# Gated trunk layer: two attention branches, long convolution, merge, output projection

A Trainium2 kernel in Tile, and a series of changes to it. Each change is traced through the code, then its result is given.

The kernel walks over `UNITS`, a list of 128 × 2048 weight tiles. `nc.sync` streams each tile into `raw` (three slots), and `nc.scalar` and `nc.vector` split it into high and low parts in `hl` (four slots). `mm_unit` multiplies the parts into four PSUM `acc` slots, and generators in `EV` evacuate the accumulators from the next unit on, in pieces separated by `yield`. The units before `i_conv` read the activations `xg`, scaled only by `norm_g`, so `ev_gate` multiplies by `rstd` afterwards; later units read the normalised `hT`, the projection units `BHL` and the output units `yHL`. Side work such as `t_strips`, `t_norm` and `t_hidden` advances by `step` between or after the halves of a unit; waits follow from the traced reads and writes and from the slots of each tag.

## The inputs

The reference program's inputs, by name, type and shape:

~~~text
x: float32 [1, 256, 2048]
norm_g: float32 [1, 2048]
final_g: float32 [2048]
w_in: float32 [1, 2048, 24576]
merge_b: float32 [1, 3, 2048]
rel_bias: float32 [32, 32]
hy_conv: float32 [1, 3, 3072]
hy_w1: float32 [1, 33, 64]
hy_b1: float32 [1, 64]
hy_freq: float32 [1, 2, 64]
hy_w2: float32 [1, 64, 64]
hy_b2: float32 [1, 64]
hy_w3: float32 [1, 64, 4096]
hy_skip: float32 [1, 2, 1024]
diff_lam: float32 [1, 4, 64]
diff_g: float32 [1, 128]
w_proj: float32 [1, 3, 1024, 2048]
w_out: float32 [1, 2048, 2048]
~~~

## The kernel

This version passes the check below. Parts that the changes do not touch are left out, as marked.

~~~python
import math
from contextlib import ExitStack
import numpy as np
import concourse.bass as bass
import concourse.tile as tile
from concourse import mybir
from concourse._compat import with_exitstack
F32 = mybir.dt.float32
F32R = mybir.dt.float32r
AF = mybir.ActivationFunctionType
OP = mybir.AluOpType
S = 256
D = 2048
KT = 16
BW = 1024
HEADS = 8
NEG = 1e30
EPS = 1e-6
PSUM = bass.MemoryType.PSUM
DRAM = bass.MemoryType.DRAM
TWO_PI = 2.0 * math.pi
MAGIC = 12582912.0
# ... lines 23 to 25 left out
PI_CLAMP = 3.1415925
# ... lines 27 to 31 left out
    def a(kind, cols, n, src="w_in", **k):
        nk = 2048 // n
        for t in range(KT // nk):
            units.append(dict(kind=kind, lay="a", cols=cols, n=n, nk=nk, t=t, src=src,
                              last=(t == KT // nk - 1), **k))
# ... lines 37 to 66 left out
UNITS = _plan()
NU = len(UNITS)
NS = 4
def _stream(w_in, w_proj, w_out):
    ws = np.empty((NU, 128, 2048), w_in.dtype)
    wi = w_in.reshape(KT, 128, -1)
    wo = w_out.reshape(KT, 128, -1)
    wp = w_proj.reshape(3, 8, 128, D)
    for q in range(NS):
        dst = ws[q].reshape(128, NS, 4, 128)
        for j in range(NS):
            c = UNITS[j]["c"]
            dst[:, j] = wi[4 * q:4 * q + 4, :, c:c + 128].transpose(1, 0, 2)
    for i, u in enumerate(UNITS):
        if i < NS:
            continue
        if u["lay"] == "b":
            ws[i].reshape(128, KT, 128)[:] = wi[:, :, u["c"]:u["c"] + 128].transpose(1, 0, 2)
        elif u["lay"] == "a":
            src = wi if u["src"] == "w_in" else wo
            dst = ws[i].reshape(128, u["nk"], u["n"])
            for j, c in enumerate(u["cols"]):
                dst[:, :, 128 * j:128 * j + 128] = \
                    src[u["t"] * u["nk"]:(u["t"] + 1) * u["nk"], :, c:c + 128].transpose(1, 0, 2)
        else:
            dst = ws[i].reshape(128, 2, 8, 128)
            for j in range(2):
                c = (2 * u["dp"] + j) * 128
                dst[:, j] = wp[u["n"], :, :, c:c + 128].transpose(1, 0, 2)
    return ws
def _order():
    return np.concatenate([np.arange(0, S, 2), np.arange(1, S, 2)])
def _bucket(rel):
    rel = np.asarray(rel)
    nb, me = 16, 8
    n = np.abs(rel)
    nf = np.maximum(n, 1).astype(np.float64)
    large = me + np.floor(np.log(nf / me) / math.log(1024 / me) * (nb - me) + 1e-9).astype(np.int64)
    large = np.minimum(large, nb - 1)
    return (rel > 0) * nb + np.where(n < me, n, large)
def _constants():
    c = {}
    m = np.arange(256) - 127
    d = np.clip(np.concatenate([2 * m - 1, 2 * m, 2 * m + 1]), -255, 255)
    oh = np.zeros((35, 768), np.float32)
    oh[_bucket(d), np.arange(768)] = -1.0
    oh[32] = np.where(np.abs(d) <= 64, 0.0, NEG)
    oh[33] = np.where(d % 4 == 0, 0.0, NEG)
    oh[34] = np.where(d % 16 == 0, 0.0, NEG)
    c["onehot"] = oh
    ind = np.zeros((3, 32), np.float32)
    for g in range(3):
        ind[g, 8 * g:8 * g + 8] = 1.0
    c["tabl"] = ind
    i = np.arange(128)[:, None].astype(np.float64)
    w = 2 * np.pi * (np.arange(128)[None] + 0.5) / 512
    mats = [np.cos(w * 2 * i), np.sin(w * 2 * i), np.cos(w * (2 * i + 1)), np.sin(w * (2 * i + 1))]
    c["dft"] = np.stack([x for x in mats], 1).astype(np.float32)
    c["idft"] = np.stack([x.T / 256.0 for x in mats], 1).astype(np.float32)
    L = S
    t = np.linspace(0.0, 1.0, L)[:, None]
    wv = 2.0 * math.pi * np.arange(L)[:, None] / L
    fb = np.linspace(1e-4, 15, 16)[None]
    z = np.concatenate([t, np.cos(fb * wv), -np.sin(fb * wv)], -1)
    c["zT"] = np.ascontiguousarray(z[_order()].T).astype(np.float32)
    deltas = np.abs(np.linspace(math.log(1e-2) / 1.5, math.log(1e-2) / 0.3, BW))[None]
    decay = np.exp(-t * deltas)[_order()]
    c["decay"] = np.ascontiguousarray(
        decay.reshape(2, 128, 4, 256).transpose(2, 1, 0, 3)).astype(np.float32)
    c["ident"] = np.eye(128, dtype=np.float32)
    return c
@with_exitstack
def trunk_kernel(ctx: ExitStack, tc: tile.TileContext, A, out, dbg=None):
    nc = tc.nc
    ctx.enter_context(tc.manual_schedule())
    base = ctx.enter_context(tc.tile_pool(name="base", bufs=1))
    psum = ctx.enter_context(tc.tile_pool(name="psum", bufs=1, space=PSUM))
    dram = ctx.enter_context(tc.tile_pool(name="dram", bufs=1, space=DRAM))
    phase = {}
    raw, hl, acc_of = {}, {}, {}
    def load(i):
        if i < NU:
            raw[i] = base.tile([128, 2048], F32, name=f"raw{i}", tag="raw", bufs=3)
            n = 2 if i < NS else 1
            for h in range(n):
                c = slice(2048 // n * h, 2048 // n * (h + 1))
                nc.sync.dma_start(raw[i][:, c], A["ws"][i][:, c])
    def split_part(i, h, c):
        if (i, h) not in hl:
            hl[i, h] = base.tile([128, 2, 1024], F32R, name=f"hl{i}_{h}", tag="hl", bufs=4)
        t = hl[i, h][:, :, c]
        src = raw[i][:, 1024 * h:1024 * h + 1024][:, c]
        nc.scalar.copy(t[:, 0], src)
        nc.vector.tensor_tensor(t[:, 1], src, t[:, 0].bitcast(F32), op=OP.subtract)
    def split_half(i, h):
        if i < NU:
            split_part(i, h, slice(0, 1024))
    def k1(name):
        return base.tile([128, 256], F32, name=name, tag="k1", bufs=8)
    def slab(name, shape, dt=F32):
        return base.tile(shape, dt, name=name, tag="slab", bufs=14)
    def k4(name, shape, dt=F32):
        return phase["ab"].tile(shape, dt, name=name, tag="k4", bufs=6)
    ab_ctx = ExitStack()
    phase["ab"] = ab_ctx.enter_context(tc.tile_pool(name="ab", bufs=1))
    ones = base.tile([128, 128], F32, name="ones")
    nc.vector.memset(ones, 1.0)
    eps = base.tile([128, 1], F32, name="eps")
    nc.vector.memset(eps, EPS)
    warm = base.tile([128, 1], F32, name="warm")
    norm_g = base.tile([128, KT], F32, name="norm_g")
    nc.scalar.dma_start(norm_g, A["norm_g"])
    raw[0] = base.tile([128, 2048], F32, name="raw0", tag="raw", bufs=3)
    xt = [k4(f"xt{c}", [128, 4, 256]) for c in range(4)]
    def load_x(c, k0=0, k1=4, eng=nc.sync):
        eng.dma_start(xt[c][:, k0:k1], A["xT"][:, 4 * c + k0:4 * c + k1, :])
    for j in range(2):
        load_x(0, 2 * j, 2 * j + 2, nc.scalar)
        c = slice(512 * j, 512 * j + 512)
        nc.sync.dma_start(raw[0][:, c], A["ws"][0][:, c])
    nc.sync.dma_start(raw[0][:, 1024:2048], A["ws"][0][:, 1024:2048])
    for i in (1, 2):
        load_x(i)
        load(i)
    load_x(3)
    nc.scalar.activation(warm, eps, AF.Sqrt)
    def const(name, shape, tag=None):
        if tag:
            t = base.tile(shape, F32, name=name, tag="k1", bufs=8)
        else:
            t = base.tile(shape, F32, name=name)
        return t
    ident = const("ident", [128, 128])
    oh = slab("oh", [35, 768])
    tabl = const("tabl", [35, 32])
    wps = psum.tile([128, 128], F32, name="wps", tag="pa")
    for j in range(16):
        nc.tensor.matmul(wps, ones, ones, start=j == 0, stop=j == 15)
    ps_strip = psum.tile([32, 2, 512], F32, name="ps_strip", tag="pb")
    def strip_products():
        for j in range(2):
            nc.tensor.matmul(ps_strip[:, j, 0:384], tabl, oh[:, 384 * j:384 * j + 384],
                             start=True, stop=True)
    w1 = const("w1", [33, 128], tag="k1")
    zT = const("zT", [33, 256], tag="k1")
    fparam = const("fparam", [128, 4])
    w2 = const("w2", [64, 128], tag="k1")
    dft = slab("dft", [128, 4, 128])
    idft = const("idft", [128, 4, 128])
    convw = const("convw", [128, 24, 3])
    merge_b = const("merge_b", [128, 48])
    diff_g = const("diff_g", [128, 1])
    def load_consts():
        for name, t in (("ident", ident), ("onehot", oh), ("tabl", tabl), ("w1", w1), ("zT", zT),
                        ("fparam", fparam), ("w2", w2), ("dft", dft), ("idft", idft), ("convw", convw),
                        ("merge_b", merge_b), ("diff_g", diff_g)):
            nc.sync.dma_start(t, A[name])
    convraw = []
    for j in range(2):
        t = base.tile([128, 260], F32, name=f"convraw{j}")
        nc.vector.memset(t[:, 0:1], 0.0)
        nc.vector.memset(t[:, 258:260], 0.0)
        convraw.append(t)
    xg = [slab(f"xg{j}", [128, 2, 512], F32R) for j in range(8)]
    def split_x(k):
        g = norm_g[:, k:k + 1]
        o = xg[k // 2][:, k % 2]
        x = xt[k // 4][:, k % 4]
        nc.scalar.activation(o[:, 0:256], x, AF.Copy, scale=g)
        nc.vector.scalar_tensor_tensor(o[:, 256:512], x, g, o[:, 0:256].bitcast(F32),
                                       op0=OP.mult, op1=OP.subtract)
    split_x(0)
    split_part(0, 0, slice(0, 512))
    for k in (1, 2, 3):
        split_x(k)
    split_part(0, 0, slice(512, 1024))
    split_half(0, 1)
    hT = base.tile([128, KT, 512], F32R, name="hT")
    rstd = base.tile([128, 256], F32, name="rstd")
    sq = base.tile([128, 2, 2], F32, name="sq")
    tok = {}
    def stats_load(j):
        tok[j] = k4(f"tok{j}", [128, 1024])
        nc.sync.dma_start(tok[j], A["x"][j // 2][:, 1024 * (j % 2):1024 * (j % 2) + 1024])
    def stats_square(j):
        nc.scalar.activation(tok[j], tok[j], AF.Square, accum_out=sq[:, j // 2, j % 2:j % 2 + 1])
    def stats_rstd():
        tot = base.tile([128, 2], F32, name="tot")
        nc.vector.tensor_tensor(tot, sq[:, :, 0], sq[:, :, 1], op=OP.add)
        pst = psum.tile([128, 256], F32, name="pst", tag="pa")
        for m in range(2):
            nc.tensor.transpose(pst[:, 128 * m:128 * m + 128], tot[:, m:m + 1].to_broadcast([128, 128]), ident)
        std = k1("std")
        nc.scalar.activation(std, pst, AF.Sqrt, scale=1.0 / D, bias=eps)
        nc.vector.reciprocal(rstd, std)
    def t_norm():
        t = {}
        for c in range(10):
# ... lines 265 to 271 left out
            if c < 8:
                t[c] = k4(f"hf{c}", [128, 2, 256])
                for k in range(2):
                    nc.vector.scalar_tensor_tensor(t[c][:, k], xt[c // 2][:, 2 * (c % 2) + k],
                                                   norm_g[:, 2 * c + k:2 * c + k + 1], rstd,
                                                   op0=OP.mult, op1=OP.mult)
            yield
    strips = dram.tile([32, 3, 256], F32, name="strips")
    def t_strips():
        st = k4("strip_sb", [32, 2, 384])
        nc.scalar.copy(st, ps_strip[:, :, 0:384])
        nc.gpsimd.dma_start(strips.rearrange("h s m -> h (s m)"), st.rearrange("h a m -> h (a m)"))
        yield
    hidHL = base.tile([128, 256], F32R, name="hidHL")
    dftHL = base.tile([128, 2, 4, 128], F32R, name="dftHL")
    idftHL = base.tile([128, 2, 4, 128], F32R, name="idftHL")
    def sine(ps, j, name):
        arg = k1(name + "a")
        nc.vector.tensor_scalar(arg, ps, fparam[:, 2 * j:2 * j + 1], fparam[:, 2 * j + 1:2 * j + 2],
                                op0=OP.add, op1=OP.mult)
        kk = k1(name + "k")
        nc.vector.tensor_scalar(kk, arg, 1.0 / TWO_PI, MAGIC, op0=OP.mult, op1=OP.add)
        nc.vector.tensor_scalar(kk, kk, MAGIC, None, op0=OP.subtract)
        for cst in (_C1, _C2, _C3):
            nc.vector.scalar_tensor_tensor(arg, kk, -cst, arg, op0=OP.mult, op1=OP.add)
        nc.vector.tensor_scalar(arg, arg, PI_CLAMP, -PI_CLAMP, op0=OP.min, op1=OP.max)
        yield
        o = k1(name + "s")
        nc.scalar.activation(o, arg, AF.Sin)
        return o
    def t_hidden():
        ps = psum.tile([128, 256], F32, name="ps_h1", tag="pb")
        nc.tensor.matmul(ps, w1, zT, start=True, stop=True)
        h1 = yield from sine(ps, 0, "h1")
        yield
        ps = psum.tile([128, 256], F32, name="ps_h2", tag="pb")
        nc.tensor.matmul(ps, w2, h1[0:64], start=True, stop=True)
        h2 = yield from sine(ps, 1, "h2")
        nc.scalar.copy(hidHL, h2)
        nc.vector.tensor_tensor(hidHL[64:128], h2[64:128], hidHL[64:128].bitcast(F32), op=OP.subtract)
        yield
        nc.scalar.copy(dftHL[:, 0], dft)
        nc.vector.tensor_tensor(dftHL[:, 1], dft, dftHL[:, 0].bitcast(F32), op=OP.subtract)
        nc.scalar.copy(idftHL[:, 0], idft)
        nc.vector.tensor_tensor(idftHL[:, 1], idft, idftHL[:, 0].bitcast(F32), op=OP.subtract)
        yield
    def mm3(o, lh, ll, rh, rl, start, stop):
        nc.tensor.matmul(o, lh, rh, start=start, stop=False)
        nc.tensor.matmul(o, lh, rl, start=False, stop=False)
        nc.tensor.matmul(o, ll, rh, start=False, stop=stop)
    def split2(x, nm):
        hi = slab(nm + "hi", [128, 2, 2, 256], F32R)
        lo = slab(nm + "lo", [128, 2, 2, 256], F32R)
        nc.scalar.copy(hi, x)
        nc.vector.tensor_tensor(lo, x, hi.bitcast(F32), op=OP.subtract)
        return hi, lo
    def forward(xh, xl, zname):
        ps = psum.tile([128, 2, 2, 256], F32, name="ps_f" + zname, tag="pb")
        for par in range(2):
            for f in range(2):
                mm3(ps[:, par, f], dftHL[:, 0, 2 * par + f], dftHL[:, 1, 2 * par + f],
                    xh(par, f), xl(par, f), True, True)
        ev = phase["ab"].tile([128, 2, 256], F32, name="ev" + zname, tag="ev", bufs=1)
        nc.scalar.copy(ev, ps[:, 0])
        z = k4(zname, [128, 2, 2, 256])
        nc.vector.tensor_tensor(z[:, :, 0], ev, ps[:, 1], op=OP.add)
        nc.vector.tensor_tensor(z[:, :, 1], ev, ps[:, 1], op=OP.subtract)
        return z
    decay = {}
    G = {}
    def filt_load(qd, o):
        w3 = k4(f"w3_{qd}_{o}", [128, 2, 256])
        nc.gpsimd.dma_start(w3, A["w3"][qd, o])
        sk = k1(f"sk{qd}_{o}")
        nc.gpsimd.dma_start(sk[0:1], A["skip"][o:o + 1, 256 * qd:256 * qd + 256])
        if o == 0:
            dc = phase["ab"].tile([128, 2, 256], F32, name=f"dc{qd}", tag="dc", bufs=1)
            nc.gpsimd.dma_start(dc, A["decay"][qd])
            decay[qd] = dc
        return w3, sk
    def t_filter(qd, o):
# ... lines 353 to 362 left out
        ps = psum.tile([128, 2, 2, 256], F32, name=f"ps_ef{qd}_{o}", tag="pb")
# ... lines 364 to 376 left out
    U = {}
    def spectra(z, g, nm):
        p1 = z
        p2 = k4("p2" + nm, [128, 2, 2, 256])
        nc.vector.tensor_tensor(p2, z, g[:, ::-1], op=OP.mult)
        nc.vector.tensor_tensor(p1, z, g, op=OP.mult)
        yield
        nc.vector.tensor_tensor(p1[:, 0], p1[:, 0], p1[:, 1], op=OP.subtract)
        nc.vector.tensor_tensor(p1[:, 1], p2[:, 0], p2[:, 1], op=OP.add)
        nc.vector.tensor_tensor(p2[:, 0], p1[:, :, 0], p1[:, :, 1], op=OP.add)
        nc.vector.tensor_tensor(p2[:, 1], p1[:, :, 0], p1[:, :, 1], op=OP.subtract)
        yield
        return p2
    def t_hyena(qd):
        yield
        ps = psum.tile([128, 2, 2, 256], F32, name=f"ps_t{qd}", tag="pb")
# ... lines 393 to 400 left out
        x1 = phase["ab"].tile([128, 2, 256], F32, name=f"x1_{qd}", tag="x1", bufs=1)
# ... lines 402 to 408 left out
        ps = psum.tile([128, 2, 256], F32, name=f"ps_i{qd}", tag="pb")
# ... lines 410 to 423 left out
        ps = psum.tile([128, 2, 256], F32, name=f"ps_o{qd}", tag="pb")
# ... lines 425 to 433 left out
    QK, V = {}, {}
# ... lines 435 to 437 left out
    ABIAS = {}
    def load_abias(h):
        t = phase["ab"].tile([128, 6, 128], F32, name=f"ab{h}", tag="ab", bufs=2)
        nc.gpsimd.dma_start(t[:, 0:3], toeplitz(h, 0, 3))
        nc.gpsimd.dma_start(t[:, 3:5], toeplitz(8 + h, 1, 2, 8 * 768))
        ABIAS[h] = t
    def t_attn_a(h):
# ... lines 445 to 447 left out
        lg = psum.tile([128, 2, 512], F32, name=f"lg{h}", tag="pa")
# ... lines 449 to 453 left out
        P = k4(f"P{h}", [128, 2, 512])
        mx = base.tile([128, 2], F32, name=f"mx{h}", tag="mx", bufs=2)
        sm = base.tile([128, 2], F32, name=f"sm{h}", tag="sm", bufs=2)
# ... lines 457 to 468 left out
        rc = base.tile([128, 2], F32, name=f"rc{h}", tag="rc", bufs=2)
# ... lines 470 to 475 left out
        pt = psum.tile([128, 8, 128], F32, name=f"pt{h}", tag="pa")
# ... lines 477 to 489 left out
        av = psum.tile([128, 2, 128], F32, name=f"av{h}", tag="pa")
# ... lines 491 to 500 left out
    CBIAS = {}
    def load_cbias(h):
        t = phase["c"].tile([128, 3, 128], F32, name=f"cb{h}", tag="cb", bufs=2)
        nc.gpsimd.dma_start(t, toeplitz(24 + h, 0, 3))
        CBIAS[h] = t
    nlam = base.tile([128, 1], F32, name="nlam")
    def lam_init():
# ... lines 508 to 514 left out
        e = base.tile([128, 2], F32, name="lam_e")
# ... lines 516 to 519 left out
    def t_attn_c(h):
        qk, v, cb = QK["c", h], V["c", h // 4], CBIAS[h]
        v0 = 128 * (h % 4)
        lg = psum.tile([128, 2, 2, 256], F32, name=f"clg{h}", tag="pa")
# ... lines 524 to 528 left out
        P = phase["c"].tile([128, 2, 2, 256], F32, name=f"cP{h}", tag="cP", bufs=1)
        mx = base.tile([128, 4], F32, name=f"cmx{h}", tag="cmx", bufs=2)
        sm = base.tile([128, 4], F32, name=f"csm{h}", tag="csm", bufs=2)
# ... lines 532 to 540 left out
        rc = base.tile([128, 2, 2], F32, name=f"crc{h}", tag="crc", bufs=2)
# ... lines 542 to 550 left out
        pt = psum.tile([128, 2, 256], F32, name=f"cpt{h}", tag="pa")
# ... lines 552 to 555 left out
        PT = phase["c"].tile([128, 2, 2, 256], F32R, name=f"cPT{h}", tag="cPT", bufs=1)
# ... lines 557 to 559 left out
        av = psum.tile([128, 2, 128], F32, name=f"cav{h}", tag="pa")
# ... lines 561 to 566 left out
    CO = {}
    def t_cnorm():
        co = CO["o"]
        ms = base.tile([128, 16], F32, name="ms")
        ps = psum.tile([128, 16], F32, name="ps_ms", tag="pb")
        prev = None
        for hp in range(5):
# ... lines 574 to 578 left out
            if hp < 4:
                prev = phase["c"].tile([128, 2, 256], F32, name=f"csq{hp}", tag="qkc", bufs=3)
# ... lines 581 to 586 left out
        for j in range(2):
            pb = psum.tile([128, 8, 128], F32, name=f"ps_bc{j}", tag="pb")
# ... lines 589 to 592 left out
            cj = co[:, 4 * j:4 * j + 4].rearrange("p h i -> p (h i)")
            nc.vector.scalar_tensor_tensor(b, cj, diff_g, b, op0=OP.mult, op1=OP.mult)
            nc.vector.tensor_tensor(b, pb.rearrange("p c i -> p (c i)"), b, op=OP.mult)
            yield
    BHL = {}
    def t_bsplit(n, alloc):
        tiles = []
        for j in range(4):
            t = alloc(f"bhl{n}_{j}", [128, 2, 512], F32R)
            src = br[n][j // 2][:, 2 * (j % 2):2 * (j % 2) + 2]
            nc.scalar.copy(t[:, :, 0:256], src)
            nc.vector.tensor_tensor(t[:, :, 256:512], src, t[:, :, 0:256].bitcast(F32), op=OP.subtract)
            tiles.append(t)
            BHL[n] = tiles
            yield
    def slab2(name, shape, dt=F32):
        return phase["n"].tile(shape, dt, name=name, tag="slab2", bufs=6)
# ... lines 610 to 616 left out
    def new_acc(i, j=0):
        t = psum.tile([128, 512], F32, name=f"acc{i}_{j}", tag="acc", bufs=4)
        return t
    def mm_unit(i, h, ms=(0, 1)):
        u = UNITS[i]
        t = hl[i, h]
        if i < NS:
            for j in (2 * h, 2 * h + 1):
                if i == 0:
                    acc_of[j] = new_acc(j)
                acc = acc_of[j]
                for k in range(4):
                    c = slice(512 * (j % 2) + 128 * k, 512 * (j % 2) + 128 * k + 128)
                    m = xg[2 * i + k // 2][:, k % 2]
                    nc.tensor.matmul(acc, t[:, 0, c], m, start=i == 0 and k == 0, stop=False)
                    nc.tensor.matmul(acc[:, 0:256], t[:, 1, c], m[:, 0:256],
                                     start=False, stop=i == NS - 1 and k == 3)
        elif u["lay"] in "bp":
            if u["lay"] == "p":
                acc = acc_of[i, h] = new_acc(i, h)
                ks, first, last = range(8), True, True
            else:
                if h == 0:
                    acc_of[i] = new_acc(i)
                acc = acc_of[i]
                ks, first, last = range(8 * h, 8 * h + 8), h == 0, h == 1
            for j, kt in enumerate(ks):
                if u["lay"] == "p":
                    m = BHL[u["n"]][kt // 2][:, kt % 2]
                elif i < i_conv:
                    m = xg[kt // 2][:, kt % 2]
                else:
                    m = hT[:, kt]
                nc.tensor.matmul(acc, t[:, 0, 128 * j:128 * j + 128], m,
                                 start=first and j == 0, stop=False)
                nc.tensor.matmul(acc[:, 0:256], t[:, 1, 128 * j:128 * j + 128], m[:, 0:256],
                                 start=False, stop=last and j == 7)
        else:
            n, nk = u["n"], u["nk"]
            if u["t"] == 0 and h == 0 and 0 in ms:
                acc_a["cur"] = [new_acc(i, m) for m in range(2)]
            acc = acc_a["cur"]
            for j in range(nk // 2):
                kt = u["t"] * nk + h * (nk // 2) + j
                src = yHL[kt // 2][:, kt % 2] if u["kind"] == "out" else hT[:, kt]
                wh, wl = t[:, 0, n * j:n * j + n], t[:, 1, n * j:n * j + n]
                for m in ms:
                    xh, xl = src[:, 128 * m:128 * m + 128], src[:, 256 + 128 * m:384 + 128 * m]
                    o = acc[m][:, 0:n]
                    nc.tensor.matmul(o, xh, wh, start=kt == 0, stop=False)
                    nc.tensor.matmul(o, xh, wl, start=False, stop=False)
                    nc.tensor.matmul(o, xl, wh, start=False, stop=kt == KT - 1)
            acc_of[i] = acc
    def half_b(acc, nm, scale=1.0):
        t = base.tile([128, 256], F32, name="eb" + nm, tag="eb", bufs=2)
        if scale == 1.0:
            nc.scalar.copy(t, acc[:, 256:512])
        else:
            nc.scalar.mul(t, acc[:, 256:512], scale)
        return t
    def summed(acc, nm, dst, scale=1.0):
        eb = half_b(acc, nm, scale)
        if scale == 1.0:
            nc.vector.tensor_tensor(dst, acc[:, 0:256], eb, op=OP.add)
        else:
            nc.vector.scalar_tensor_tensor(dst, acc[:, 0:256], scale, eb, op0=OP.mult, op1=OP.add)
    tasks = {"a": [], "b": []}
    queued = []
    place = {"a": None, "b": None}
    def ev_gate(i, u):
        if u["i"] % 4 == 0:
            br[u["br"]].append(slab(f"br{u['br']}_{u['i']}", [128, 4, 256]))
        d = br[u["br"]][u["i"] // 4][:, u["i"] % 4]
        summed(acc_of[i], f"{i}", d)
        yield
        if i < i_conv:
            nc.vector.tensor_tensor(d, d, rstd, op=OP.mult)
        yield
        nc.scalar.activation(d, d, AF.Silu)
    def ev_conv(i, u):
        eb = half_b(acc_of[i], f"{i}")
        cr = convraw[i % 2]
        ct = u["s"] * 8 + u["qd"] * 2 + u["ct"]
        v129 = cr[:, 1:259].rearrange("p (a b) -> p a b", a=2)[:, ::-1, 0:128]
        v130 = cr.rearrange("p (a b) -> p a b", a=2)
        p2 = lambda x: x.rearrange("p (a b) -> p a b", a=2)
        nc.vector.tensor_tensor(v129, p2(acc_of[i][:, 0:256]), p2(eb), op=OP.add)
        yield
        uu = k1(f"u{i}")
        nc.scalar.activation(p2(uu), v129, AF.Copy, scale=convw[:, ct, 1:2])
        yield
        nc.vector.scalar_tensor_tensor(p2(uu), v130[:, :, 0:128], convw[:, ct, 0:1], p2(uu),
                                       op0=OP.mult, op1=OP.add)
        nc.vector.scalar_tensor_tensor(p2(uu), v130[:, :, 1:129], convw[:, ct, 2:3], p2(uu),
                                       op0=OP.mult, op1=OP.add)
        U[u["qd"], u["s"], u["ct"]] = uu
# ... lines 713 to 719 left out
    def ev_av(i, u):
# ... lines 721 to 723 left out
        if u["off"] == 0:
# ... lines 725 to 730 left out
            for m in range(2):
                nc.vector.tensor_tensor(v1[:, m, 1], acc[m][:, 0:256], v1[:, m, 0].bitcast(F32),
                                        op=OP.subtract)
        else:
            v2 = V["a", u["pair"]][1]
            nc.scalar.copy(v2[:, 0, 1], acc[0][:, 0:256])
            nc.vector.tensor_copy(v2[:, 1, 1], acc[1][:, 0:256])
    def ev_aqk(i, u):
# ... lines 739 to 741 left out
        qk, qk2 = QK["a", h]
        d = k1(f"qk{i}") if g == 0 else qk2[:, 2 * g - 2 + sd]
        if sd == 0:
            put_q(i, d, -1.0 / math.sqrt(128))
        else:
            summed(acc_of[i], f"{i}", d)
        yield
# ... lines 749 to 754 left out
    def put_q(i, d, scale):
        rev = lambda x: x.rearrange("p (a i) -> p a i", a=2)[:, :, ::-1]
        p2 = lambda x: x.rearrange("p (a i) -> p a i", a=2)
        eb = half_b(acc_of[i], f"{i}", scale)
        nc.vector.scalar_tensor_tensor(rev(d), p2(acc_of[i][:, 0:256]), scale, p2(eb),
                                       op0=OP.mult, op1=OP.add)
    def ev_cv(i, u):
        if not u["last"]:
            return
        vh, vl = V["c", u["half"]] = [slab(f"cv{u['half']}_{j}", [128, 2, 512], F32R) for j in range(2)]
        acc = acc_of[i]
        for m in range(2):
            nc.scalar.copy(vh[:, m], acc[m])
            nc.vector.tensor_tensor(vl[:, m], acc[m], vh[:, m].bitcast(F32), op=OP.subtract)
            yield
    def ev_cqk(i, u):
        h = u["h"]
        t = k1(f"cqk{i}")
        lo, hi = slice(0, 64), slice(64, 128)
        if u["s"] == 0:
            qk = QK["c", h] = phase["c"].tile([128, 6, 256], F32R, name=f"qkc{h}", tag="qkc", bufs=3)
# ... lines 776 to 781 left out
            nc.vector.tensor_tensor(qk[lo, 1], t[hi], qk[hi, 1].bitcast(F32), op=OP.subtract)
        else:
            qk = QK["c", h]
            summed(acc_of[i], f"{i}", t)
# ... lines 786 to 798 left out
    def ev_merge(i, u):
        sg[u["n"], u["d"]] = k1(f"mg{i}")
        summed(acc_of[i], f"{i}", sg[u["n"], u["d"]])
        yield
        if u["n"]:
            sigmoid(u["n"], u["d"])
    def sigmoid(n, d):
        nc.scalar.activation(sg[n, d], sg[n, d], AF.Sigmoid, bias=merge_b[:, 16 * n + d:16 * n + d + 1])
    def ev_proj(i, u):
        n = u["n"]
# ... lines 809 to 813 left out
        for j in range(2):
            d = 2 * u["dp"] + j
            yd = y[d // 4][:, d % 4]
            t = k1(f"pj{i}_{j}")
            summed(acc_of[i, j], f"{i}_{j}", t)
            if n == 0:
                nc.vector.tensor_tensor(yd, t, sg[n, d], op=OP.mult)
            else:
                nc.vector.tensor_tensor(t, t, sg[n, d], op=OP.mult)
                nc.vector.tensor_tensor(yd, yd, t, op=OP.add)
            if n == 2:
                if d % 2 == 0:
                    yHL.append((slab2 if d < 4 else slab)(f"yhl{d}", [128, 2, 512], F32R))
                o = yHL[d // 2][:, d % 2]
                nc.scalar.copy(o[:, 0:256], yd)
                nc.vector.tensor_tensor(o[:, 256:512], yd, o[:, 0:256].bitcast(F32), op=OP.subtract)
            yield
    def add_out(i, ch, m):
        c = 512 * (ch % 2)
        x = xres[m][ch // 2][:, c:c + 512]
        nc.vector.tensor_tensor(x, acc_of[i][m], x, op=OP.add)
        nc.scalar.activation(fin["sq"], x, AF.Square, accum_out=fin["ss"][m][:, ch:ch + 1])
        nc.vector.tensor_tensor(x, x, fin["g"][ch // 2][:, c:c + 512], op=OP.mult)
    def ev_out(i, u):
        if not u["last"]:
            return
        for m in range(2):
            add_out(i, u["ch"], m)
            yield
    EV = dict(gate=ev_gate, conv=ev_conv, av=ev_av, aqk=ev_aqk, cv=ev_cv, cqk=ev_cqk,
              merge=ev_merge, proj=ev_proj, out=ev_out)
    def step(q):
        while tasks[q]:
            try:
                place[q] = next(tasks[q][0])
                return
            except StopIteration:
                tasks[q].pop(0)
        place[q] = None
    def drain(q):
        while tasks[q]:
            step(q)
    tasks["b"] += [t_strips(), t_norm(), t_hidden(), t_filter(0, 0)]
    first = {}
    for i, u in enumerate(UNITS):
        first.setdefault((u["kind"], u.get("br"), u.get("n") if u["kind"] in ("merge",) else None), i)
    i_conv = first["conv", None, None]
    i_cgate = first["gate", 2, None]
    i_c = first["cv", None, None]
    i_n = [first["merge", None, n] for n in range(3)]
    i_out = first["out", None, None]
    c_ctx, n_ctx = ExitStack(), ExitStack()
    early = []
    for i in range(NU):
        if i == i_conv:
            load_abias(0)
            load_abias(1)
        if i == i_c:
            drain("a")
            drain("b")
            ab_ctx.close()
            phase["c"] = c_ctx.enter_context(tc.tile_pool(name="c", bufs=1))
            CO["o"] = phase["c"].tile([128, 8, 256], F32, name="co")
            for h in range(2):
                load_cbias(h)
            lam_init()
            tasks["b"].append(t_bsplit(0, slab))
        if i == i_n[0] + 18:
            drain("a")
            c_ctx.close()
            phase["n"] = n_ctx.enter_context(tc.tile_pool(name="n", bufs=1))
# ... lines 885 to 887 left out
        if i == i_out:
            for m in range(2):
                xres.append([])
                for j in range(2):
                    t = slab2(f"xres{m}_{j}", [128, 1024])
                    nc.gpsimd.dma_start(t, A["x"][m][:, 1024 * j:1024 * j + 1024])
                    xres[m].append(t)
                fin.setdefault("ss", []).append(base.tile([128, 4], F32, name=f"ss{m}"))
            fin["g"] = []
            for j in range(2):
                t = slab(f"fing{j}", [128, 1024])
                nc.gpsimd.dma_start(t, bass.AP(tensor=A["final_g"].tensor,
                                               offset=A["final_g"].offset + 1024 * j,
                                               ap=[[0, 128], [1, 1024]]))
                fin["g"].append(t)
            fin["sq"] = phase["n"].tile([128, 512], F32, name="fsq")
            nc.scalar.activation(fin["sq"][:, 0:1], eps, AF.Sqrt)
        if i < NS:
            evs = []
        elif i == NS:
            evs = [0, 1]
        elif i == NS + 1:
            evs = [2, 3, 4]
        else:
            evs = [i - 1]
        evs = [EV[UNITS[e]["kind"]](e, UNITS[e]) for e in evs]
        for e in evs:
            next(e, None)
        if i <= NS + 2:
            early += evs
            evs = []
        elif i == NS + 3:
            evs = early + evs
        if i < NS - 1:
            for k in range(4 * i + 4, 4 * i + 8):
                split_x(k)
        split_half(i + 1, 0)
        for e in evs:
            next(e, None)
        split_half(i + 1, 1)
        for e in evs:
            for _ in e:
                pass
        load(i + 3)
        if i in (1, 2):
            stats_load(2 * i - 2)
            stats_load(2 * i - 1)
        if i == 2:
            load_consts()
        if i in (3, 4):
            stats_square(2 * i - 6)
            stats_square(2 * i - 5)
        if i >= NU - 2:
            continue
        mm_unit(i, 0)
        if i == NS + 2:
            stats_rstd()
            strip_products()
        late = [q for q in "ab" if place[q] == "late"]
        if i > NS + 2:
            for q in "ab":
                if q not in late:
                    step(q)
        mm_unit(i, 1)
        for q in late:
            step(q)
        if NS + 2 < i < i_conv:
            step("b")
        for q, t in queued:
            tasks[q].append(t)
        del queued[:]
    for m in range(2):
        st = base.tile([128, 4], F32, name=f"st{m}")
        nc.vector.tensor_reduce(st[:, 0:1], fin["ss"][m][:, 0:3], axis=mybir.AxisListType.X, op=OP.add)
        nc.vector.tensor_scalar(st[:, 0:1], st[:, 0:1], 1.0 / D, EPS, op0=OP.mult, op1=OP.add)
        for i in (NU - 2, NU - 1):
            for h in range(2):
                mm_unit(i, h, (m,))
        o0, o1 = xres[m]
        for j in range(2):
            c = slice(512 + 256 * j, 768 + 256 * j)
            nc.vector.tensor_tensor(o1[:, c], acc_of[NU - 1][m][:, 256 * j:256 * j + 256], o1[:, c], op=OP.add)
        nc.scalar.activation(fin["sq"][:, 0:256], o1[:, 512:768], AF.Square, accum_out=st[:, 1:2])
        nc.vector.scalar_tensor_tensor(fin["sq"][:, 256:512], o1[:, 768:1024], 1.0, o1[:, 768:1024],
# ... lines 972 to 977 left out
        nc.scalar.activation(o0[:, 512:896], o0[:, 512:896], AF.Copy, scale=rs)
        nc.vector.tensor_scalar(o1[:, 0:512], o1[:, 0:512], rs, None, op0=OP.mult)
        nc.sync.dma_start(out[m][:, 1024:1536], o1[:, 0:512])
        nc.vector.tensor_scalar(o0[:, 896:1024], o0[:, 896:1024], rs, None, op0=OP.mult)
        nc.vector.scalar_tensor_tensor(o1[:, 512:1024], o1[:, 512:1024], rs, fin["g"][1][:, 512:1024],
                                       op0=OP.mult, op1=OP.mult)
        nc.scalar.dma_start(out[m][:, 0:512], o0[:, 0:512])
        nc.sync.dma_start(out[m][:, 512:1024], o0[:, 512:1024])
        nc.scalar.dma_start(out[m][:, 1536:2048], o1[:, 512:1024])
    n_ctx.close()
def _arrays(x, norm_g, final_g, w_in, merge_b, rel_bias, hy_conv, hy_w1, hy_b1, hy_freq, hy_w2, hy_b2,
            hy_w3, hy_skip, diff_lam, diff_g, w_proj, w_out):
    a = _constants()
    pi = _order()
    x2 = x[0]
    a["ws"] = _stream(w_in[0], w_proj[0], w_out[0])
    a["xT"] = x2[pi].T.reshape(KT, 128, S).transpose(1, 0, 2)
    a["x"] = x2[pi].reshape(2, 128, D)
    a["norm_g"] = norm_g[0].reshape(KT, 128).T
    a["final_g"] = final_g
    a["merge_b"] = merge_b[0].reshape(48, 128).T
    a["tabl"] = np.concatenate([rel_bias, a["tabl"]], 0)
    a["convw"] = hy_conv[0].reshape(3, 24, 128).transpose(2, 1, 0)
    a["w1"] = np.concatenate([hy_w1[0]] * 2, 1)
    a["w2"] = np.concatenate([hy_w2[0]] * 2, 1)
    fp = np.stack([hy_b1[0], hy_freq[0, 0], hy_b2[0], hy_freq[0, 1]], 1)
    a["fparam"] = np.concatenate([fp, fp], 0)
    w3 = hy_w3[0].reshape(64, 2, 2, 4, 256).transpose(3, 1, 0, 2, 4)
    a["w3"] = np.concatenate([w3, w3], 2)
    a["skip"] = hy_skip[0]
    a["lamp"] = diff_lam[0]
    a["diff_g"] = diff_g[0].reshape(128, 1)
    return {k: np.ascontiguousarray(v) for k, v in a.items()}
def kernel(**inputs):
# ... lines 1012 to 1016 left out
    for k, v in arrays.items():
        aps[k] = nc.dram_tensor(f"in_{k}", v.shape, mybir.dt.from_np(v.dtype), kind="ExternalInput").ap()
        feed[f"in_{k}"] = v
    o = nc.dram_tensor("out_0", (S, D), F32, kind="ExternalOutput").ap()
# ... lines 1021 to 1026 left out
~~~

## The check

Each version is built for the chip and then run in the instruction-level simulator with its race detector on. The run must end, and the outputs must be finite and agree with the reference within bounds. A version can fail by a data race (a PSUM bank conflict among them), a semaphore race, a deadlock, NaN or inf, wrong values, a read of memory that it has not written, or a refusal by the build. The simulator fills memory that was never written with NaN and refuses most reads of bytes that still belong to an earlier tile. Tile gives a tile its slot at its first write; tiles of one tag take their slots in the order in which the code first writes them, while other ready work may be reordered; a deadlock over slots is found when the kernel is built.

## Change 1, to the kernel above

This one passes the check and is taken as given; some later changes start from it.

~~~diff
--- before.py
+++ after.py
@@ -175,13 +175,13 @@
     nc.vector.memset(eps, EPS)
     warm = base.tile([128, 1], F32, name="warm")
     norm_g = base.tile([128, KT], F32, name="norm_g")
-    nc.scalar.dma_start(norm_g, A["norm_g"])
+    nc.sync.dma_start(norm_g, A["norm_g"])
     raw[0] = base.tile([128, 2048], F32, name="raw0", tag="raw", bufs=3)
     xt = [k4(f"xt{c}", [128, 4, 256]) for c in range(4)]
-    def load_x(c, k0=0, k1=4, eng=nc.sync):
-        eng.dma_start(xt[c][:, k0:k1], A["xT"][:, 4 * c + k0:4 * c + k1, :])
+    def load_x(c, k0=0, k1=4):
+        nc.sync.dma_start(xt[c][:, k0:k1], A["xT"][:, 4 * c + k0:4 * c + k1, :])
     for j in range(2):
-        load_x(0, 2 * j, 2 * j + 2, nc.scalar)
+        load_x(0, 2 * j, 2 * j + 2)
         c = slice(512 * j, 512 * j + 512)
         nc.sync.dma_start(raw[0][:, c], A["ws"][0][:, c])
     nc.sync.dma_start(raw[0][:, 1024:2048], A["ws"][0][:, 1024:2048])
@@ -190,14 +190,16 @@
         load(i)
     load_x(3)
     nc.scalar.activation(warm, eps, AF.Sqrt)
-    def const(name, shape, tag=None):
+    def const(name, shape, eng=None, tag=None):
         if tag:
             t = base.tile(shape, F32, name=name, tag="k1", bufs=8)
         else:
             t = base.tile(shape, F32, name=name)
+        (eng or nc.gpsimd).dma_start(t, A[name])
         return t
     ident = const("ident", [128, 128])
     oh = slab("oh", [35, 768])
+    nc.gpsimd.dma_start(oh, A["onehot"])
     tabl = const("tabl", [35, 32])
     wps = psum.tile([128, 128], F32, name="wps", tag="pa")
     for j in range(16):
@@ -212,15 +214,11 @@
     fparam = const("fparam", [128, 4])
     w2 = const("w2", [64, 128], tag="k1")
     dft = slab("dft", [128, 4, 128])
+    nc.gpsimd.dma_start(dft, A["dft"])
     idft = const("idft", [128, 4, 128])
     convw = const("convw", [128, 24, 3])
     merge_b = const("merge_b", [128, 48])
     diff_g = const("diff_g", [128, 1])
-    def load_consts():
-        for name, t in (("ident", ident), ("onehot", oh), ("tabl", tabl), ("w1", w1), ("zT", zT),
-                        ("fparam", fparam), ("w2", w2), ("dft", dft), ("idft", idft), ("convw", convw),
-                        ("merge_b", merge_b), ("diff_g", diff_g)):
-            nc.sync.dma_start(t, A[name])
     convraw = []
     for j in range(2):
         t = base.tile([128, 260], F32, name=f"convraw{j}")
@@ -688,7 +686,6 @@
             br[u["br"]].append(slab(f"br{u['br']}_{u['i']}", [128, 4, 256]))
         d = br[u["br"]][u["i"] // 4][:, u["i"] % 4]
         summed(acc_of[i], f"{i}", d)
-        yield
         if i < i_conv:
             nc.vector.tensor_tensor(d, d, rstd, op=OP.mult)
         yield
@@ -863,7 +860,6 @@
     i_n = [first["merge", None, n] for n in range(3)]
     i_out = first["out", None, None]
     c_ctx, n_ctx = ExitStack(), ExitStack()
-    early = []
     for i in range(NU):
         if i == i_conv:
             load_abias(0)
@@ -913,11 +909,6 @@
         evs = [EV[UNITS[e]["kind"]](e, UNITS[e]) for e in evs]
         for e in evs:
             next(e, None)
-        if i <= NS + 2:
-            early += evs
-            evs = []
-        elif i == NS + 3:
-            evs = early + evs
         if i < NS - 1:
             for k in range(4 * i + 4, 4 * i + 8):
                 split_x(k)
@@ -929,33 +920,30 @@
             for _ in e:
                 pass
         load(i + 3)
-        if i in (1, 2):
-            stats_load(2 * i - 2)
-            stats_load(2 * i - 1)
-        if i == 2:
-            load_consts()
-        if i in (3, 4):
-            stats_square(2 * i - 6)
-            stats_square(2 * i - 5)
+        if i in (0, 1):
+            stats_load(2 * i)
+            stats_load(2 * i + 1)
+        if i in (2, 3):
+            stats_square(2 * i - 4)
+            stats_square(2 * i - 3)
         if i >= NU - 2:
             continue
         mm_unit(i, 0)
-        if i == NS + 2:
-            stats_rstd()
+        if i == 1:
             strip_products()
         late = [q for q in "ab" if place[q] == "late"]
-        if i > NS + 2:
+        if i > NS - 1:
             for q in "ab":
                 if q not in late:
                     step(q)
         mm_unit(i, 1)
         for q in late:
             step(q)
-        if NS + 2 < i < i_conv:
-            step("b")
         for q, t in queued:
             tasks[q].append(t)
         del queued[:]
+        if i == NS - 1:
+            stats_rstd()
     for m in range(2):
         st = base.tile([128, 4], F32, name=f"st{m}")
         nc.vector.tensor_reduce(st[:, 0:1], fin["ss"][m][:, 0:3], axis=mybir.AxisListType.X, op=OP.add)
~~~

## Change 2, to the kernel above

~~~diff
--- before.py
+++ after.py
@@ -147,7 +147,7 @@
     def load(i):
         if i < NU:
             raw[i] = base.tile([128, 2048], F32, name=f"raw{i}", tag="raw", bufs=3)
-            n = 2 if i < NS else 1
+            n = 2 if i == 0 else 1
             for h in range(n):
                 c = slice(2048 // n * h, 2048 // n * (h + 1))
                 nc.sync.dma_start(raw[i][:, c], A["ws"][i][:, c])
@@ -178,13 +178,12 @@
     nc.scalar.dma_start(norm_g, A["norm_g"])
     raw[0] = base.tile([128, 2048], F32, name="raw0", tag="raw", bufs=3)
     xt = [k4(f"xt{c}", [128, 4, 256]) for c in range(4)]
-    def load_x(c, k0=0, k1=4, eng=nc.sync):
-        eng.dma_start(xt[c][:, k0:k1], A["xT"][:, 4 * c + k0:4 * c + k1, :])
-    for j in range(2):
-        load_x(0, 2 * j, 2 * j + 2, nc.scalar)
-        c = slice(512 * j, 512 * j + 512)
+    def load_x(c):
+        nc.sync.dma_start(xt[c], A["xT"][:, 4 * c:4 * c + 4, :])
+    load_x(0)
+    for h in range(2):
+        c = slice(1024 * h, 1024 * h + 1024)
         nc.sync.dma_start(raw[0][:, c], A["ws"][0][:, c])
-    nc.sync.dma_start(raw[0][:, 1024:2048], A["ws"][0][:, 1024:2048])
     for i in (1, 2):
         load_x(i)
         load(i)
~~~

The change loads `xt[0]` in one transfer on `nc.sync`, loads `raw[0]` in two halves, and loads the next units' `raw` tiles in one transfer each. Two things are to be checked: whether the new transfers write every byte of `raw` and `xt` that `split_part` and `split_x` read, and whether every remaining call of `load_x` and `load` fits the new definitions.

`load_x(0)` writes `xt[0]` whole, the four blocks `4 * c:4 * c + 4` of `A["xT"]`. The loop over `h` writes columns 0 to 1023 and 1024 to 2047 of `raw[0]`. `split_part(0, 0, slice(0, 512))` and `split_part(0, 0, slice(512, 1024))` read inside the first half, and `split_half(0, 1)` reads the second. In `load`, `n` is 1 for every unit after 0, so `c` is `slice(0, 2048)` and one transfer writes the full tile that both calls of `split_half` read. `split_x(k)` reads `xt[k // 4][:, k % 4]`, which lies in a fully written tile. Each split is traced after its transfer and waits for it.

The other calls of `load_x` are `load_x(i)` for 1 and 2 and `load_x(3)`, each with one argument, as the new definition takes. `load` is called with 1, 2 and `i + 3`, never with 0, so `raw[0]` is written only by the explicit loop. The first writes still run `xt[0]` to `xt[3]` in `k4`, four of six slots, and `raw[0]` to `raw[2]` in three slots.

Verdict: it passes the check.

Result: the version passed the check.

## Change 3, to the kernel above

~~~diff
--- before.py
+++ after.py
@@ -247,7 +247,9 @@
     tok = {}
     def stats_load(j):
         tok[j] = k4(f"tok{j}", [128, 1024])
-        nc.sync.dma_start(tok[j], A["x"][j // 2][:, 1024 * (j % 2):1024 * (j % 2) + 1024])
+        if j == 0:
+            nc.gpsimd.tensor_copy(tok[j][:, 0:1], xt[3][:, 0, 0:1])
+        nc.gpsimd.dma_start(tok[j], A["x"][j // 2][:, 1024 * (j % 2):1024 * (j % 2) + 1024])
     def stats_square(j):
         nc.scalar.activation(tok[j], tok[j], AF.Square, accum_out=sq[:, j // 2, j % 2:j % 2 + 1])
     def stats_rstd():
@@ -283,8 +285,8 @@
         nc.gpsimd.dma_start(strips.rearrange("h s m -> h (s m)"), st.rearrange("h a m -> h (a m)"))
         yield
     hidHL = base.tile([128, 256], F32R, name="hidHL")
-    dftHL = base.tile([128, 2, 4, 128], F32R, name="dftHL")
-    idftHL = base.tile([128, 2, 4, 128], F32R, name="idftHL")
+    dftHL = base.tile([128, 2, 4, 128], F32R, name="dftHL", tag="w4", bufs=2)
+    idftHL = base.tile([128, 2, 4, 128], F32R, name="idftHL", tag="w4", bufs=2)
     def sine(ps, j, name):
         arg = k1(name + "a")
         nc.vector.tensor_scalar(arg, ps, fparam[:, 2 * j:2 * j + 1], fparam[:, 2 * j + 1:2 * j + 2],
~~~

The change issues the `tok` loads from `nc.gpsimd`, after a one-column copy from `xt[3]` into `tok[0]`, and gives `dftHL` and `idftHL` a shared tag `w4` with two slots. Two things are to be checked: whether the `tok` loads can get their `k4` slots without blocking work queued behind them on `nc.gpsimd`, and whether `dftHL` and `idftHL` each keep a slot while read.

The six `k4` slots hold `xt[0]` to `xt[3]` and, from unit 1, `tok[0]` and `tok[1]`. The copy into `tok[0][:, 0:1]` is now that tile's first write; it reads one column of `xt[3]`, loaded by `load_x(3)` on `nc.sync`. The transfer that follows overwrites the column and is ordered after the copy because both write it. The load of `tok[2]`, in unit 2, waits on `nc.gpsimd` for `stats_square(0)` in unit 3. Before that square, `nc.scalar` needs `tok[0]`, issued earlier on the same queue, and weights up to `raw[4]`, which come from `nc.sync`. After the load of `tok[3]`, which waits for `stats_square(1)` in the same way, the next printed work on `nc.gpsimd` is the `strips` transfer, first reached by the step in unit 7. The square depends on nothing behind the wait, so the queue moves on.

`dftHL` and `idftHL` have the same shape and are the two printed tiles made with the tag `w4`, which has two slots. `t_hidden` writes `dftHL` first and `idftHL` second. Each takes its own slot, neither waits for the other's release, and both stay in place while `forward` and the inverse transform read them.

Verdict: it passes the check.

Result: the version passed the check.

## Change 4, on top of change 1

~~~diff
--- before.py
+++ after.py
@@ -175,13 +175,13 @@
     nc.vector.memset(eps, EPS)
     warm = base.tile([128, 1], F32, name="warm")
     norm_g = base.tile([128, KT], F32, name="norm_g")
-    nc.sync.dma_start(norm_g, A["norm_g"])
+    nc.scalar.dma_start(norm_g, A["norm_g"])
     raw[0] = base.tile([128, 2048], F32, name="raw0", tag="raw", bufs=3)
     xt = [k4(f"xt{c}", [128, 4, 256]) for c in range(4)]
-    def load_x(c, k0=0, k1=4):
-        nc.sync.dma_start(xt[c][:, k0:k1], A["xT"][:, 4 * c + k0:4 * c + k1, :])
+    def load_x(c, k0=0, k1=4, eng=nc.sync):
+        eng.dma_start(xt[c][:, k0:k1], A["xT"][:, 4 * c + k0:4 * c + k1, :])
     for j in range(2):
-        load_x(0, 2 * j, 2 * j + 2)
+        load_x(0, 2 * j, 2 * j + 2, nc.scalar)
         c = slice(512 * j, 512 * j + 512)
         nc.sync.dma_start(raw[0][:, c], A["ws"][0][:, c])
     nc.sync.dma_start(raw[0][:, 1024:2048], A["ws"][0][:, 1024:2048])
~~~

The change issues the loads of `norm_g` and of the two halves of `xt[0]` from `nc.scalar` instead of `nc.sync`. Two things are to be checked: whether `split_x` waits for `norm_g` and both halves of `xt[0]` now that they come from another queue, and whether the first writes of the `k4` tiles keep an order in which each gets its slot.

`norm_g` is written by one transfer, and `xt[0]` by two: `load_x(0, 0, 2, nc.scalar)` covers blocks 0 and 1, and `load_x(0, 2, 4, nc.scalar)` covers blocks 2 and 3. `split_x(0)` and `split_x(1)` read the first half, `split_x(2)` and `split_x(3)` the second, and all four read `norm_g`. Those reads, on `nc.scalar` and `nc.vector`, are traced after the transfers, so each carries a wait for the transfer's completion. The Trainium skill's page "DMA: Bandwidth & Descriptors" states that the data has landed once the full increment has arrived, and it lists ACT as an issuer of plain transfers.

In the tag `k4` the first writes in code order are `xt[0]`, `xt[1]`, `xt[2]`, `xt[3]`, then `tok[0]` and `tok[1]` in unit 0. That makes six tiles for six slots, so none of these waits for a release, whichever queue issues it. The transfers now on `nc.scalar` therefore start without a slot wait and hold nothing back there. `tok[2]` waits for `stats_square(0)`, which needs only transfers issued before it.

Verdict: it passes the check.

Result: the version passed the check.

## Change 5, on top of change 1

~~~diff
--- before.py
+++ after.py
@@ -929,10 +929,11 @@
         if i >= NU - 2:
             continue
         mm_unit(i, 0)
-        if i == 1:
+        if i == NS + 2:
+            stats_rstd()
             strip_products()
         late = [q for q in "ab" if place[q] == "late"]
-        if i > NS - 1:
+        if i > NS + 2:
             for q in "ab":
                 if q not in late:
                     step(q)
~~~

The change moves `strip_products` to the unit `NS + 2`, adds a `stats_rstd` call there beside the existing one, and starts the task steps after that unit. Two things are to be checked: whether the second `stats_rstd` call can get its `tot`, `pst` and `std` slots and rewrite `rstd` safely, and whether `t_norm` has written all of `hT` before `mm_unit` reads it from `i_conv` on.

`stats_rstd` runs at the end of unit 3 and again in unit 6. The second `tot` reuses its one slot after the transposes, `pst` gets `pa` after the first `AF.Sqrt`, and `std` is the fifth tile in eight `k1` slots. `sq` is last written in unit 3, so `rstd` is rewritten with the same values, after its earlier readers.

A branch has eight gate units, since `t_bsplit` reads two slabs of four. The 14 `slab` slots hold `oh`, `dft`, eight `xg` and four such slabs, and `ev_gate` tests `i < i_conv` because some gates come later, those of branch 2 from `i_cgate` on. Branches 0 and 1 thus precede `i_conv`, which is 16. Queue `b` now gets one step per unit from unit 7. Unit 7 runs `t_strips`; units 8 to 15 run trips 0 to 7 of `for c in range(10)`, the last of which forms `hf7`.

In unit 16, `mm_unit(16, 0)` reads `hT` rows 0 to 7, the step runs trip 8, and `mm_unit(16, 1)` reads rows 8 to 15. Trip 9, which ends `t_norm`, comes in unit 17. The last rows of `hT` are read before they are fully written.

Verdict: it reads memory that it has not written, or goes out of bounds.

Result: the version read memory that it had not written, or went out of bounds.

~~~text
RuntimeError: Attempt to read data for sbuf tensor hT_167 (id: 41) accessed memory that's partially uninitialized
~~~

## Change 6, on top of change 1

~~~diff
--- before.py
+++ after.py
@@ -928,6 +928,8 @@
             stats_square(2 * i - 3)
         if i >= NU - 2:
             continue
+        if i == NS:
+            stats_rstd()
         mm_unit(i, 0)
         if i == 1:
             strip_products()
@@ -942,8 +944,6 @@
         for q, t in queued:
             tasks[q].append(t)
         del queued[:]
-        if i == NS - 1:
-            stats_rstd()
     for m in range(2):
         st = base.tile([128, 4], F32, name=f"st{m}")
         nc.vector.tensor_reduce(st[:, 0:1], fin["ss"][m][:, 0:3], axis=mybir.AxisListType.X, op=OP.add)
~~~

The change moves the `stats_rstd` call from the end of the iteration `NS - 1` to just before `mm_unit(i, 0)` in the iteration `NS`. Two things are to be checked: whether `rstd` is written before the first `ev_gate` step that multiplies by it, and whether `pst` gets its `pa` slot and all of `sq` is ready when the transposes run.

The only printed write of `rstd` is `nc.vector.reciprocal(rstd, std)` in `stats_rstd`. It is now traced in unit `NS`, which is 4, directly before `mm_unit(i, 0)`. The same unit opens with `evs = [0, 1]`, builds the two `ev_gate` generators and calls `next(e, None)` on each. In the version it starts from, `ev_gate` has no `yield` between `summed(acc_of[i], f"{i}", d)` and the multiplication. The first `next` therefore also traces `nc.vector.tensor_tensor(d, d, rstd, op=OP.mult)`, because 0 and 1 are below `i_conv`.

That multiplication stands ahead of `split_half`, `load` and `stats_rstd` in the code. The tracked dependency then runs the wrong way: the `reciprocal` must wait for this reader, and nothing makes the reader wait for the `reciprocal`.

The second place is in order. All four entries of `sq` are written by the end of unit 3, and `pst` takes the `pa` slot that `wps` left. It comes too late, since the gate of unit 0 has already read `rstd` with nothing written in it.

Verdict: it reads memory that it has not written, or goes out of bounds.

Result: the version read memory that it had not written, or went out of bounds.

~~~text
RuntimeError: Attempt to read data for sbuf tensor rstd_168 (id: 42) accessed memory that's uninitialized
~~~

## Change 7, to the kernel above

~~~diff
--- before.py
+++ after.py
@@ -944,7 +944,7 @@
             stats_rstd()
             strip_products()
         late = [q for q in "ab" if place[q] == "late"]
-        if i > NS + 2:
+        if i > NS - 1:
             for q in "ab":
                 if q not in late:
                     step(q)
~~~

The change starts the per-unit steps of the task queues at the unit `NS` instead of `NS + 3`, leaving `stats_rstd` and `strip_products` where they are. Two things are to be checked: whether the `k4` slots taken by `strip_sb` and the `hf` tiles are free at their new places, and whether `ps_strip` and `rstd` are written before `t_strips` and `t_norm` read them.

`xt[0]` to `xt[3]` hold four of the six `k4` slots, and `tok[2]` and `tok[3]` hold the other two after the squares of unit 3. `stats_square(2)` and `stats_square(3)` are traced in unit 4 ahead of `mm_unit(4, 0)`, so the slots of `tok[2]` and `tok[3]` are released for `strip_sb` and `hf0`. The slots are no obstacle.

`ps_strip` is written only by `strip_products`, which stays under `if i == NS + 2:` and so runs in unit 6. With `if i > NS - 1:` the first call of `step("b")` comes in unit 4, after `mm_unit(4, 0)`. The head of queue `b` is `t_strips()`, and its first piece is `nc.scalar.copy(st, ps_strip[:, :, 0:384])`. That copy is traced two units before the two matmuls that fill `ps_strip`, so no dependency makes it wait, and it reads PSUM columns that no matmul has written.

A second fault lies behind it. The step in unit 5 starts `t_norm`, whose `hf0` reads `rstd` before `stats_rstd` in unit 6. The copy of `ps_strip` comes one step earlier and is met first.

Verdict: it reads memory that it has not written, or goes out of bounds.

Result: the version read memory that it had not written, or went out of bounds.

~~~text
RuntimeError: Attempt to read data for psum tensor ps_strip_115 (id: 2) accessed memory that's uninitialized
~~~

## Change 8, on top of change 1

~~~diff
--- before.py
+++ after.py
@@ -928,6 +928,8 @@
             stats_square(2 * i - 3)
         if i >= NU - 2:
             continue
+        if i == NS:
+            stats_rstd()
         mm_unit(i, 0)
         if i == 1:
             strip_products()
~~~

The change adds a second call of `stats_rstd`, before `mm_unit(i, 0)` in the iteration `NS`, and keeps the call at the end of the iteration `NS - 1`. Two things are to be checked: whether the second call's `tot`, `pst` and `std` can get their slots, and whether the readers of `rstd` on either side of the rewrite see complete, correct values.

Each call makes one `tot`, one `pst` and one `std`. `tot` has a single slot: the second is written once the first call's two transposes have read the first. `pst` shares the one `pa` slot, which the first call gives back when `nc.scalar.activation(std, pst, AF.Sqrt, scale=1.0 / D, bias=eps)` has read it. `k1` has eight slots, and `w1`, `zT`, `w2` and the two `std` tiles make five. Every release comes from an instruction of the first call, traced in unit 3, and none of those waits for anything from the second call.

In unit 4 the gates of units 0 and 1 multiply by `rstd` in their first `next`. They are traced after the first `reciprocal` and before the second, so they read a complete value, and the second `reciprocal` waits for them. The gates of units 2, 3 and 4 and the first `t_norm` step come in unit 5 and wait for the rewrite. `sq` is last written by `stats_square(3)` in unit 3, so both calls compute the same `rstd`.

Verdict: it passes the check.

Result: the version passed the check.

## Change 9, on top of change 1

~~~diff
--- before.py
+++ after.py
@@ -219,6 +219,11 @@
     convw = const("convw", [128, 24, 3])
     merge_b = const("merge_b", [128, 48])
     diff_g = const("diff_g", [128, 1])
+    def load_consts():
+        for name, t in (("ident", ident), ("onehot", oh), ("tabl", tabl), ("w1", w1), ("zT", zT),
+                        ("fparam", fparam), ("w2", w2), ("dft", dft), ("idft", idft), ("convw", convw),
+                        ("merge_b", merge_b), ("diff_g", diff_g)):
+            nc.sync.dma_start(t, A[name])
     convraw = []
     for j in range(2):
         t = base.tile([128, 260], F32, name=f"convraw{j}")
@@ -686,6 +691,7 @@
             br[u["br"]].append(slab(f"br{u['br']}_{u['i']}", [128, 4, 256]))
         d = br[u["br"]][u["i"] // 4][:, u["i"] % 4]
         summed(acc_of[i], f"{i}", d)
+        yield
         if i < i_conv:
             nc.vector.tensor_tensor(d, d, rstd, op=OP.mult)
         yield
~~~

The change adds a definition of `load_consts` and restores a `yield` in `ev_gate` between `summed` and the multiplication by `rstd`. Two things are to be checked: whether every constant is still loaded before its first read, and whether the main loop drives each `ev_gate` generator through its `Silu` before its result is read.

In the version it starts from, `const` issues `(eng or nc.gpsimd).dma_start(t, A[name])` when it makes each tile, and `oh` and `dft` have their own `nc.gpsimd.dma_start` lines. That version dropped the call of `load_consts` from the main loop, and this diff restores only the definition, so the constants are still loaded once, before the loop. `strip_products` reads `tabl` and `oh` in unit 1, `stats_rstd` reads `ident` at the end of unit 3, and `t_hidden` reads its weights later still. Each read is traced after its transfer.

With the added `yield`, `ev_gate` has three pieces: `summed`, the multiplication by `rstd`, and `AF.Silu`. A unit calls `next(e, None)` before `split_half(i + 1, 0)`, again before `split_half(i + 1, 1)`, and then exhausts the generator with `for _ in e:`. The three pieces thus run in that order within one unit. The first multiplication falls in unit 4, after `stats_rstd` at the end of unit 3. All three pieces are traced ahead of the unit's `mm_unit` and `step` calls, as the two pieces were before the diff, so no task can read a gate slab between them.

Verdict: it passes the check.

Result: the version passed the check.
